# A change to a kernel

A Trainium2 kernel in raw Bass. Each change is traced through the code before it is run; then its result is given, and at the end why.

## The inputs

From the reference program:

~~~python
D_MODEL = 1024
BATCH = 1
SEQ = 512
DEPTH = 2
N_MIXERS = 2
HEAD_DIM_A = 64
DIL_GROUPS = ((128, 1), (512, 4), (2048, 16))
HEADS_PER_GROUP_A = 6
N_HEADS_A = HEADS_PER_GROUP_A * len(DIL_GROUPS)
WIDTH_A = N_HEADS_A * HEAD_DIM_A
N_BUCKETS = 32
T5_MAX_DISTANCE = 1024
N_HEADS_B = 16
QK_NOPE_DIM = 64
QK_ROPE_DIM = 32
V_HEAD_DIM = 64
Q_LORA_RANK = 256
KV_LORA_RANK = 128
WIDTH_B = N_HEADS_B * V_HEAD_DIM
IN_B = Q_LORA_RANK + KV_LORA_RANK + QK_ROPE_DIM + WIDTH_B
ROPE_THETA = 10000.0
Q_BLOCK = 128
DEPTH_A = (DEPTH + N_MIXERS - 1) // N_MIXERS
DEPTH_B = DEPTH // N_MIXERS
DEEPNORM_ALPHA = (2.0 * DEPTH) ** 0.25
DEEPNORM_BETA = (8.0 * DEPTH) ** -0.25
LN_EPS = 1e-5
RMS_EPS = 1e-6
NEG_INF = -1e30
N_META = 16
D_RNN = D_MODEL
LRU_HEADS = 16
LRU_HEAD_DIM = D_RNN // LRU_HEADS
CONV_A = 4
LRU_C = 8.0
D_CONV = D_MODEL
CONV_B = 3
N_GROUPS = 4
EXPERTS_PER_GROUP = 8
N_EXPERTS = N_GROUPS * EXPERTS_PER_GROUP
TOP_K = 2
D_EXPERT = D_MODEL // 2
BLK = 128
def setup_inputs(seed=0):
    out = dict(first_inputs(seed))
    for name, value in second_inputs(seed + 1).items():
        if name != "x":
            out[name + "_2"] = value
    return out
def setup_inputs(seed=0):
    import zlib
    import numpy as np
    out = dict(_drawn_inputs(seed))
    spreads = {}
    factors = {'c': 2.848,
     'rel_bias': 8.0,
     'ada_b': 8.0,
     'a_w_in': 4.845,
     'a_w_out': 6.33,
     'b_w_in': 2.958,
     'b_q_norm': 8.0,
     'b_w_uq': 8.0,
     'b_kv_norm': 8.0,
     'b_w_out': 2.967,
     'lru_conv_b_2': 3.353,
     'lru_b_a_2': 41.419,
     'lru_b_i_2': 21.352,
     'moe_b_group_2': 5.532,
     'moe_b_expert_2': 17.858}
    for name, (base, spread) in spreads.items():
        noise = np.random.default_rng([zlib.crc32(name.encode()), seed]).standard_normal(out[name].shape)
        drawn = base * np.exp(spread * noise) if base else spread * noise
        out[name] = __import__('jax').numpy.asarray(drawn.astype(out[name].dtype))
    for name, factor in factors.items():
        out[name] = (out[name] * factor).astype(out[name].dtype)
    return out
~~~

## The kernel

This version passes the check below. Parts that the changes do not touch are left out, as marked.

~~~python
from contextlib import ExitStack
import numpy as np
import concourse.bass as bass
from concourse import mybir
F32 = mybir.dt.float32
BF16 = mybir.dt.bfloat16
I32 = mybir.dt.int32
U32 = mybir.dt.uint32
ALU = mybir.AluOpType
ACT = mybir.ActivationFunctionType
AX = mybir.AxisListType
P = 128
D = 1024
DC = D // P
S = 512
NT = S // P
META = 16
TM = META + S
# ... lines 19 to 33 left out
NE = 32
NG = 4
EPG = NE // NG
FE = 512
FC = FE // P
CAP = 64
# ... lines 40 to 45 stand in the diff
ALPHA = 4.0 ** 0.25
LN_EPS = 1e-5
RMS_EPS = 1e-6
# ... lines 49 to 57 left out
def constants():
# ... lines 59 to 75 left out
    rot = np.stack([np.concatenate([cos, cos]), np.concatenate([-sin, sin])], axis=1).astype(np.float32)
# ... lines 77 to 79 left out
def expert_stream(l):
    out = [("expert", l, (e, w)) for e in range(FIXED) for w in range(2)] + [("expert", l, (e, 2)) for e in range(FIXED)]
    for e in range(FIXED, NE):
        out += [("expert", l, (e, w)) for w in range(2)] + [("expert", l, (e - 1, 2))] * (e > FIXED)
# ... lines 84 to 102 left out
TURN = {k: n for n, k in enumerate(STREAM)}
def place_slabs():
    slot, use, prev, last, ring_at = [], [], [], {}, 0
    for n, (kind, l, _) in enumerate(STREAM):
        if kind == "expert":
            i = n - TURN[("expert", l, (0, 0))]
            cycle = [(ring_at + j) % RING for j in range(RING)] + list(range(RING, SLABS))
# ... lines 110 to 118 left out
assert 3 * NE % SLABS == 0
# ... lines 120 to 127 left out
HEAVY_AT = tuple(range(FIXED, FIXED + 4 * HEAVY, 4))
def expert_ranks():
    light = iter(range(HEAVY, NE - FIXED))
    return [NE - FIXED + s if s < FIXED else HEAVY_AT.index(s) if s in HEAVY_AT else next(light) for s in range(NE)]
RANK = expert_ranks()
# ... lines 133 to 138 stand in the diff
    j = []
    for i, t in enumerate(order):
        j += [f"{out}_{t}"] + ([f"router{l}_{order[i - 2]}"] if i > 1 else [])
    return j + [f"router{l}_{t}" for t in order[-2:]] + [f"ranks{l}", f"table{l}"]
# ... lines 143 to 169 left out
for _i, (_l, _s) in enumerate(LATE_MODS):
    FILL_A.setdefault(MOD_AT[_i], []).append(f"mod{_l}_{_s}")
# ... lines 172 to 178 left out
assert len(JOB) == len(JOBS)
UNITS_A = [(0, 2 * c + i, n) for c in range(GC) for n in range(NT) for i in range(2)] + \
# ... lines 181 to 187 left out
def build(nc, a, out):
    with ExitStack() as ctx:
        def sb(name, shape, dt=F32):
            return ctx.enter_context(nc.sbuf_tensor(name, shape, dt))
        def sem(name):
            return ctx.enter_context(nc.semaphore(name))
        ring = sb("ring", [P, RING * SLAB])
        arena = sb("arena", [P, 24576])
        lnp = sb("lnp", [P, 2, D])
        gate_b = sb("gate_b", [P, D])
        ident = sb("ident", [P, P])
        ones = sb("ones", [P, P])
        before = sb("before", [P, P], BF16)
# ... lines 201 to 207 left out
        expert_of = arena[:, 24528:24560]
        group_of = sb("group_of", [P, NE])
        negm = sb("negm", [P, GROUPS, NT, HPG])
        den = sb("den", [P, GROUPS, NT, HPG])
        nmax = sb("nmax", [P, 8])
# ... lines 213 to 218 stand in the diff
        over_i = sb("over_i", [1, NOVER + 1], I32)
        gates = sb("gates", [P, 2, 5])
        ps = ctx.enter_context(nc.psum_tensor("ps", [P, 8, 512], F32))
        def at(o, n):
            return arena[:, o:o + n]
        X = at(0, 5 * D).rearrange("p (t d) -> p t d", d=D)
        HT = at(5120, DC * TM).rearrange("p (c t) -> p c t", t=TM)
        R0 = 9344
# ... lines 227 to 231 left out
        pt_a = [at(4608, 512), at(R0 + 14592, 512), lnp[:, 1, 0:512], lnp[:, 1, 512:D]]
        x_first = at(qkv_at[1], NT * D).rearrange("p (t d) -> p t d", d=D)
# ... lines 234 to 239 left out
        rows_t = at(R0 + 12288, S)
        rows_s = at(R0 + 12800, S)
        vB = at(0, NT * D).rearrange("p (t f) -> p t f", f=D)
# ... lines 243 to 259 left out
        tB = at(R0 + 13732, TM)
        xcs = [at(R0 + 8192 + TM * i, TM) for i in range(2)]
        NC_ = S + 2
# ... lines 263 to 272 stand in the diff
        rw = at(R0 + 12288, 2 * DC * 36).rearrange("p (l c n) -> p l c n", l=2, c=DC)
        rb = at(R0 + 12864, 72).rearrange("p (l n) -> p l n", l=2)
        lg = at(R0 + 12936, 5 * 40).rearrange("p (t n) -> p t n", n=40)
# ... lines 276 to 289 left out
        need_i = at(23936 + NE * 6, NE).bitcast(I32)
        rank_i = at(24160, 5 * NE).bitcast(I32).rearrange("p (t n) -> p t n", n=NE)
        row_of = at(R0, 10).rearrange("p (t k) -> p t k", k=2)
# ... lines 293 to 299 stand in the diff
        ovt = at(R0 + 6656, NOVER * NE)[0:1].rearrange("p (j e) -> p j e", e=NE)
        column_no = at(R0 + 14976, P)
        block_no = at(R0 + 15104, NBLK)
        assign_no = at(R0 + 15160, 10)
        part_no = at(R0 + 15170, 1)
        ovf = at(RT + 1250, NOVER + 1)
# ... lines 306 to 315 left out
        x1_d = dram("x1_rows", [S, D])
        h_d = [dram(f"h_rows{l}", [(TM, S)[l], D]) for l in range(2)]
        ya_d = [dram(f"assignment_rows{l}", [2 * (TM, S)[l], D]) for l in range(2)]
# ... lines 319 to 323 left out
        consts_in, numbers_set, hot_ready = sem("consts_in"), sem("numbers_set"), sem("hot_ready")
# ... lines 325 to 344 left out
        fac_in, fac_exp = sem("fac_in"), sem("fac_exp")
        s_ready, root_ready = sem("s_ready"), sem("root_ready")
        lam_a, lam_b = sem("lam_a"), sem("lam_b")
# ... lines 348 to 354 stand in the diff
        zg_ready, gate_done = sem("zg_ready"), sem("gate_done")
        yo_sent = [sem(f"yo_sent{i}") for i in range(2)]
        yin_in = [sem(f"yin_in{t}") for t in range(5)]
        alpha_done, scale_ready = sem("alpha_done"), sem("scale_ready")
        comb_done = sem("comb_done")
        ov = [{n: sem(f"over_{n}{l}") for n in ("w", "x", "xt", "xc", "g", "t", "z", "hs", "tg", "h", "y", "yo", "out")}
# ... lines 361 to 367 left out
        def tokens(tile):
            return slice(0, META) if tile == 4 else slice(META + P * tile, META + P * (tile + 1))
# ... lines 370 to 376 left out
        def taken(eng, name):
            eng.wait_ge(proj_free[JOB[name] % 2], JOB[name] // 2 + 1)
# ... lines 379 to 384 stand in the diff
            eng.wait_ge(proj_done, JOB[name] + 1)
        def backwards(ap):
            dims = [list(x) for x in ap.ap]
            step, n = dims[-1]
            return bass.AP(ap.tensor, ap.offset + step * (n - 1), dims[:-1] + [[-step, n]])
        def spread(ap, at_dim, n):
            dims = [list(x) for x in ap.ap]
            return bass.AP(ap.tensor, ap.offset, dims[:at_dim] + [[0, n]] + dims[at_dim:])
# ... lines 393 to 405 left out
        def consumed(turn):
            kind, l, s = STREAM[turn]
            if kind == "expert":
                at_, w = s
                return (gate_done, gu_ready, y_ready)[w], NBS * l + BLOCKS_TO[at_]
            last = {
                "ada": lambda: f"mod{l}_{s}",
                "win_a": lambda: f"qkv{s[1]}_{(2, 5, 9)[s[0]]}" if s[0] < 3 else f"sgA_{3 * s[1] + 2}",
# ... lines 414 to 417 left out
                "lru_in": lambda: f"{'ux' if s > 1 else 'uy'}_{3 + 4 * (s % 2)}",
                "lru_out": lambda: "outC_3",
                "sc_in": lambda: f"{('bg', 'cg', 'cv')[s[0]]}_{3 + 4 * s[1]}",
# ... lines 421 to 423 left out
        def source(kind, l, s):
# ... lines 425 to 434 left out
            if kind == "win_b":
                lo = (0, 416, 928)[s]
                return cols_(a["b_w_in"][0], lo, (416, 512, 512)[s])
# ... lines 438 to 447 left out
            if kind == "sc_in":
                return cols_(a["sc_w_in_2"][0], D * s[0] + 512 * s[1], 512)
            return rows_(a["sc_w_out_2"][0], 512 * s, 512)
        def expert_source(l, e, w):
            t = a[("moe_w_gate_2", "moe_w_up_2", "moe_w_down_2")[w]][l]
            t = t[bass.ds(e, 1)] if not isinstance(e, int) else t[e:e + 1]
# ... lines 454 to 458 left out
        def expert_slab(turn, w):
            return shaped(turn, DC, FE) if w < 2 else shaped(turn, 2, 2 * D)
# ... lines 461 to 463 left out
        def _(sp):
# ... lines 465 to 469 left out
            def experts(l):
                chosen, first = {}, TURN[("expert", l, (0, 0))]
                for _, _, (at_, w) in expert_stream(l):
                    turn = TURN[("expert", l, (at_, w))]
                    if (at_, w) == (FIXED, 0):
                        sp.wait_ge(order_ready, l + 1)
                    if at_ < FIXED:
                        chosen[at_] = at_
                    elif w == 0:
                        chosen[at_] = sp.value_load(order_i[RANK[at_]:RANK[at_] + 1, 0:1], min_val=0, max_val=NE - 1)
                    if PREV[turn] is not None:
                        sp.wait_ge(*consumed(PREV[turn]))
                    if turn == first + RING:
                        done(sp, f"router{l}_3")
                    if turn == first + RING + 1:
                        sp.wait_ge(*((yT_ready, DC) if l == 0 else (comb_done, COMBINED[(3, 3)] + 1)))
                    sp.dma_start(expert_slab(turn, w), expert_source(l, chosen[at_], w)).then_inc(slab_landed[SLOT[turn]], 16)
                o, base = ov[l], TURN[("expert", l, (0, 0))]
                sp.wait_ge(y_ready, NBS * (l + 1))
                sp.wait_ge(route_ready, l + 1)
                n_over = sp.value_load(over_i[0:1, NOVER:NOVER + 1], min_val=0, max_val=NOVER)
                with sp.If(n_over > 0):
                    for j in range(NOVER):
                        with sp.If(n_over > j):
# ... lines 494 to 496 left out
                            for w in range(3):
                                sp.dma_start(expert_slab(base + w, w), expert_source(l, e, w)).then_inc(o["w"], 16)
# ... lines 499 to 516 left out
        def _(pe):
# ... lines 518 to 561 left out
            def router(l):
                def tile(t):
# ... lines 564 to 567 left out
                    b0, _ = begin(f"router{l}_{t}")
# ... lines 569 to 571 left out
            SPLIT = META + 3 * P
# ... lines 573 to 585 left out
            def feature_major(name, w, cols_, moving, m=P):
                lo = SPLIT if name in started else 0
# ... lines 588 to 605 left out
            def modulation(l, s):
                acc = slab(TURN[("ada", l, s)])[:, 0:512]
                pe.wait_ge(mod_sum, 6 * l + s + 1)
                b0, _ = begin(f"mod{l}_{s}")
# ... lines 610 to 619 left out
            b0, _ = begin("params")
            end(pe.transpose(b0[:, 0:NROWS], prow[0:NROWS, :], ident[0:NROWS, 0:NROWS]))
            b0, _ = begin("taps")
# ... lines 623 to 626 left out
            for g in range(3):
                b0, _ = begin(f"toep{g}")
# ... lines 629 to 634 left out
            def qkv(g, i):
# ... lines 636 to 644 left out
                else:
                    n = i - 6
                    b0, _ = begin(f"qkv{g}_{i}")
# ... lines 648 to 654 left out
            def rows_job(name):
                g = int(name[-1])
                pe.wait_ge(probs_ready, (24, 30, 36)[g])
                b0, _ = begin(name)
# ... lines 659 to 661 left out
            def scores_a(u):
# ... lines 663 to 669 left out
                lo, c = 64 * (h % 2), h // 2
# ... lines 671 to 679 left out
            def width_a(u):
                g, _, n = UNITS_A[u]
# ... lines 682 to 733 left out
            for c in range(9):
                b0, _ = begin(f"fac_{c}")
# ... lines 736 to 752 left out
            b0, _ = begin("rms0")
            end(product(b0, [(ones[:], sgB[:, 0, :]), (ones[:], sgB[:, 1, :])]))
            b0, _ = begin("rms1")
# ... lines 756 to 775 left out
            def qn_kn(h):
                b0, _ = begin(f"qn_{h}")
                end(product(b0[0:QW, :], [(wq[:, k, QW * h:QW * (h + 1)], latB[:, k, :]) for k in range(2)]))
                b0, _ = begin(f"kn_{h}")
# ... lines 780 to 784 left out
            def scores_b(u):
# ... lines 786 to 795 left out
                b = ps[:, 4 + U % 2, :]
                pe.matmul(b, qB[h % 4][0:QW, P * t:P * (t + 1)], kB[h % 4][0:QW, :], start=True, stop=True)\
                  .then_inc(scores_ready, 1)
            def pv_b(u):
# ... lines 800 to 805 left out
                o = ps[:, (7, 3)[pair % 2], P * t:P * (t + 1)]
# ... lines 807 to 828 left out
            parts_b = [(shaped(turns[k // 4], 4, D), k % 4) for k in range(DC)]
# ... lines 830 to 833 left out
            out_and_turn(2, 1, range(NT), lambda t: token_major(f"outB_{t}", t, lambda k: oT_b[:, k, P * t:P * (t + 1)],
                                                                [(shaped(turns[k // 4], 4, D), k % 4) for k in range(DC)]),
                         early=[(f"{n}_0", t, shaped(t, DC, 512), slice(0, P), BOTH)
                                for n, t in (("uy", TURN[("lru_in", 0, 0)]), ("ux", TURN[("lru_in", 0, 2)]))])
            ht_wait(pe, 2)
            def lru_gates(c):
                pe.wait_ge(bd_in[c % 2], 16 * 4 * (c // 2 + 1))
                pe.wait_ge(xc_ready, c + 1)
                for i, name in enumerate(("ra", "ri")):
                    b0, b1 = begin(f"{name}_{c}")
# ... lines 844 to 846 left out
            for c in range(DC):
                for s, name in ((c // 4, "uy"), (2 + c // 4, "ux")):
                    turn = TURN[("lru_in", 0, s)]
                    landed(pe, turn)
                    feature_major(f"{name}_{c}", shaped(turn, DC, 512), slice(P * (c % 4), P * (c % 4 + 1)), BOTH)
# ... lines 852 to 858 left out
            parts_c = [(shaped(turns[k // 4], 4, D), k % 4) for k in range(DC)]
# ... lines 860 to 862 left out
            out_and_turn(3, 2, (4, 0, 1, 2, 3), lambda t: token_major(f"outC_{t}", t, lambda k: yT[:, k, tokens(t)],
                                                                      [(shaped(turns[k // 4], 4, D), k % 4) for k in range(DC)]),
                         router(0), hold=True)
            def route(l):
                tiles = range(5 if l == 0 else 4)
                pe.wait_ge(onehot_ready, l + 1)
                b0, _ = begin(f"ranks{l}")
# ... lines 870 to 872 left out
                b0, _ = begin(f"table{l}")
                n = 2 * len(tiles)
                for i in range(n):
                    r = rows_of(i // 2)
# ... lines 877 to 885 stand in the diff
                    for i in range(2):
                        ins = pe.matmul(ps[CAP * i:CAP * (i + 1), bank_, 256 * j:256 * (j + 1)], rows_t[:, k, :],
                                        w[:, k, 256 * i:256 * (i + 1)], start=k == 0, stop=k == DC - 1)
                return ins
            def turn_hidden(src, bank_):
                for c in range(2):
                    ins = pe.transpose(ps[:, bank_, P * c:P * (c + 1)], src[:, c:256:2], ident[:])
                return ins
            def down(w, hidden, bank_):
                for k in range(FC):
                    for i in range(2):
                        o = D * (k % 2) + 512 * i
# ... lines 898 to 918 stand in the diff
                    pe.wait_ge(hb_ready, B - 1)
                pe.wait_ge(hs_ready, B + 1)
                turn_hidden(hs[B % 2], 4 + B % 2).then_inc(tg_ready, 1)
            def block_out(l, n):
                B = NBS * l + n
                td = TURN[("expert", l, (BLOCKS[n][0], 2))]
# ... lines 925 to 928 left out
                down(expert_slab(td, 2), hb[B % 2], 6 + B % 2).then_inc(y_ready, 1)
            def over_blocks(l):
                o, base = ov[l], TURN[("expert", l, (0, 0))]
                pe.wait_ge(route_ready, l + 1)
                n_over = pe.value_load(over_i[0:1, NOVER:NOVER + 1], min_val=0, max_val=NOVER)
                with pe.If(n_over > 0):
# ... lines 935 to 945 stand in the diff
                            down(expert_slab(base + 2, 2), hb[0], 6).then_inc(o["y"], 1)
                            pe.wait_ge(o["yo"], j + 1)
                        with pe.Else():
                            pe.nop()
                with pe.Else():
                    pe.nop()
# ... lines 952 to 966 stand in the diff
            route(0)
            experts(0)
# ... lines 969 to 971 left out
            start_early([(f"{n}_0", t, shaped(t, DC, 512), slice(0, P), HALVES)
# ... lines 973 to 975 left out
            for c in range(DC):
                for t, name in ((1, "cg"), (2, "cv"), (0, "bg")):
                    turn = TURN[("sc_in", 0, (t, c // 4))]
                    landed(pe, turn)
                    feature_major(f"{name}_{c}", shaped(turn, DC, 512), slice(P * (c % 4), P * (c % 4 + 1)),
# ... lines 981 to 986 left out
            out_and_turn(5, 4, range(NT), lambda t: token_major(f"outD_{t}", t, lambda k: zT[:, k, P * t:P * (t + 1)],
                                                                [(shaped(turns[k // 4], 4, D), k % 4) for k in range(DC)]),
# ... lines 989 to 991 left out
            assert count[0] == len(JOBS)
        GELU_C = float(np.sqrt(2.0 / np.pi))
        ztmp = at(R0 + 13056, D)
# ... lines 995 to 1000 left out
        def SENT(l, par):
            return 16 * ((NBS * (l + 1) + 1 - par) // 2)
        def halves(ap2):
            return ap2.rearrange("p (a b) -> p a b", a=2)
        def job_bank(name, n=512):
            return ps[:, bank(name), 0:n]
        def job_pair(name, n=512):
            return ps[:, bank(name):bank(name) + 2, 0:n]
# ... lines 1009 to 1015 left out
        def _(act):
# ... lines 1017 to 1036 left out
            def turn_copy(k, t):
# ... lines 1038 to 1041 left out
                if k >= 2:
                    ins = act.activation(HT[:, 0:4, tokens(t)], src[:, 0:4 * r].rearrange("p (c t) -> p c t", t=r), ACT.Copy)
# ... lines 1044 to 1087 left out
            def pt_copy(U, pT):
# ... lines 1089 to 1092 left out
                act.activation(pT[U % 4][:, 0:w], ps[:, (6, 1)[U % 2], 0:w], ACT.Copy).then_inc(pt_copied, 1)
            for i in range(10):
                qkv_out(0, i)
            for u in range(NUA + 1):
                if u < NUA:
# ... lines 1098 to 1104 left out
                    else:
                        for n in range(NT):
                            t = slice(P * n, P * (n + 1))
# ... lines 1108 to 1130 left out
            for i in range(4):
                act.activation(kB[i][NOPE:QW, :], krB[0:ROPE, :], ACT.Copy).then_inc(kr_ready, 1)
# ... lines 1133 to 1138 left out
            for t in range(NT):
                done(act, f"vB_{t}")
                free(act.activation(halves(vB[:, t, :]), job_pair(f"vB_{t}"), ACT.Copy), f"vB_{t}")
            def qn_kn_out(h):
                for name, dst, n in ((f"qn_{h}", qB[h % 4], QW), (f"kn_{h}", kB[h % 4], NOPE)):
# ... lines 1144 to 1146 left out
                    free(act.activation(dst[0:n, :], job_bank(name)[0:n, :], ACT.Copy), name)
# ... lines 1148 to 1151 left out
            for u in range(NUB + 2):
                if u < NUB:
# ... lines 1154 to 1156 left out
                    act.activation(scores_sb[U % 3], ps[:, 4 + U % 2, :], ACT.Exp, bias=nmax[:, 4 + U % 4:5 + U % 4],
# ... lines 1158 to 1177 left out
            for c in range(DC):
# ... lines 1179 to 1186 left out
                    act.wait_ge(xc_ready, c)
                free(act.activation(halves(upad[:, 3:TM + 3]), job_pair(f"ux_{c}", 264), ACT.Copy), f"ux_{c}")
                if c:
# ... lines 1190 to 1200 stand in the diff
                    act.wait_ge(hs_ready, B - 1)
                act.activation(zg[B % 2], ps[:, 2 + B % 2, 0:256], ACT.Tanh, scale=0.5).then_inc(tanh_ready, 1)
            def yo_copy(B):
                act.wait_ge(y_ready, B + 1)
                if B >= 2:
# ... lines 1206 to 1219 stand in the diff
                n_over = act.value_load(over_i[0:1, NOVER:NOVER + 1], min_val=0, max_val=NOVER)
                with act.If(n_over > 0):
# ... lines 1222 to 1228 stand in the diff
                            if j == 0:
                                act.wait_ge(yo_sent[0], SENT(l, 0))
                            else:
                                act.wait_ge(o["out"], 16 * j)
                            act.activation(yo[0], ps[:, 6, :], ACT.Copy).then_inc(o["yo"], 1)
# ... lines 1234 to 1244 left out
            for c in range(DC):
# ... lines 1246 to 1248 left out
                free(act.activation(halves(cgs[c % 2]), job_pair(f"cg_{c}", 257), ACT.Copy), f"cg_{c}")
# ... lines 1250 to 1255 left out
        def _(vec):
# ... lines 1257 to 1295 left out
            def modulation(l, s):
                name = f"mod{l}_{s}"
# ... lines 1298 to 1329 left out
            def logits(l):
                def tile(t):
                    r, name = rows_of(t), f"router{l}_{t}"
# ... lines 1333 to 1580 left out
            for c in range(DC):
# ... lines 1582 to 1589 left out
                xc = xcs[c % 2]
                step(vec.tensor_scalar(xc, upad[:, 0:TM], col("conv_w", c), col("conv_b", c), ALU.mult, ALU.add))
                for k in range(1, 4):
                    ins = vec.scalar_tensor_tensor(xc, upad[:, k:TM + k], col("conv_w", 8 * k + c), xc, ALU.mult, ALU.add)
# ... lines 1594 to 1602 left out
            def route(l):
# ... lines 1604 to 1653 left out
                mark(vec.tensor_scalar(need_i, load, float(CAP - 1), None, ALU.add))
# ... lines 1655 to 1657 left out
                mark(vec.tensor_scalar(need_i, need_i, 6, None, ALU.arith_shift_right))
                mark(vec.tensor_scalar(ci, ci, 6, None, ALU.arith_shift_right))
                settle()
                mark(vec.tensor_reduce(rank, compared, AX.X, ALU.add))
# ... lines 1662 to 1668 stand in the diff
                free(vec.scalar_tensor_tensor(A, T_, float(-CAP), c, ALU.mult, ALU.add), name)
                taken(vec, name)
                settle()
                mark(vec.tensor_reduce(cnt[0:NE, 0, 0:1], key[0:NE], AX.X, ALU.add))
                mark(vec.tensor_tensor(need, need, heavy, ALU.subtract))
                mark(vec.scalar_tensor_tensor(over_at, heavy, float(1 - NBS), base_of, ALU.add, ALU.add))
# ... lines 1675 to 1692 left out
                for i in range(2 * nt):
                    t, k = i // 2, i % 2
                    mark(vec.tensor_scalar(row_hot[:, i, :], column_no, row_of[:, t, k:k + 1], None, ALU.is_equal))
                    vec.tensor_scalar(block_hot[:, i, :], block_no, block_of[:, t, k:k + 1], assign_no[:, i:i + 1],
                                      ALU.is_equal, ALU.mult).then_inc(hot_ready, 1)
                name = f"table{l}"
                done(vec, name)
                step(vec.tensor_scalar(emptied, job_bank(name, NBLK), 0.0, float(EMPTY), ALU.is_equal, ALU.mult))
                free(vec.scalar_tensor_tensor(emptied, job_bank(name, NBLK), -1.0, emptied, ALU.add, ALU.add), name)
# ... lines 1702 to 1709 stand in the diff
                step(vec.tensor_scalar(ovf[0:1, 0:NOVER], ovf[0:1, 0:NOVER], float(NE - 1), None, ALU.min))
                vec.tensor_copy(over_i[0:1, :], ovf[0:1, :]).then_inc(route_ready, 1)
            def turned_hidden(bank_):
                return ps[:, bank_, 0:256].rearrange("p (c h t) -> p h c t", c=2, h=2)
            def hidden(B):
                vec.wait_ge(tanh_ready, B + 1)
                z, b = zg[B % 2], 2 + B % 2
                vec.scalar_tensor_tensor(z, z, 1.0, ps[:, b, 0:256], ALU.add, ALU.mult).then_inc(zg_ready, 1)
# ... lines 1718 to 1720 left out
                vec.scalar_tensor_tensor(hs[B % 2], z, 0.5, ps[:, b, 256:512], ALU.mult, ALU.mult).then_inc(hs_ready, 1)
# ... lines 1722 to 1726 left out
            def experts(l):
                for n in range(NBS):
                    if n == 2:
                        alpha(l)
                    hidden(NBS * l + n)
                    hidden_copy(NBS * l + n)
                o = ov[l]
                n_over = vec.value_load(over_i[0:1, NOVER:NOVER + 1], min_val=0, max_val=NOVER)
                vec.wait_ge(y_ready, NBS * (l + 1))
                with vec.If(n_over > 0):
                    for j in range(NOVER):
                        with vec.If(n_over > j):
                            vec.wait_ge(o["t"], j + 1)
                            vec.scalar_tensor_tensor(zg[0], zg[0], 1.0, ps[:, 2, 0:256], ALU.add, ALU.mult).then_inc(o["z"], 1)
                            vec.wait_ge(o["z"], j + 1)
                            vec.scalar_tensor_tensor(hs[0], zg[0], 0.5, ps[:, 2, 256:512], ALU.mult, ALU.mult).then_inc(o["hs"], 1)
                            vec.wait_ge(o["tg"], j + 1)
# ... lines 1744 to 1787 left out
        def _(pool):
# ... lines 1789 to 1794 left out
            mark(pool.memset(ident[:], 0.0))
# ... lines 1796 to 1798 left out
            pool.affine_select(out=ident[:], in_=ident[:], compare_op=ALU.not_equal, fill=1.0, base=0,
                               pattern=[[-1, P]], channel_multiplier=1).then_inc(pool_set, 1)
            pool.memset(ones_h[:], 1.0).then_inc(pool_set, 1)
            pool.affine_select(out=before[:], in_=before[:], compare_op=ALU.is_gt, fill=0.0, base=0,
                               pattern=[[1, P]], channel_multiplier=-1).then_inc(pool_set, 1)
# ... lines 1804 to 1806 left out
            mark(pool.iota(expert_of[:], pattern=[[1, NE]], base=0, channel_multiplier=0, allow_small_or_imprecise_dtypes=True))
            mark(pool.iota(key_bias[:], pattern=[[-1, NE]], base=NE - 1, channel_multiplier=0, allow_small_or_imprecise_dtypes=True))
            mark(pool.memset(upper[:], 0.0))
            settle()
            for e in range(FIXED):
                mark(pool.memset(key_bias[:, e:e + 1], -1e6 * (e + 1)))
                settle()
            mark(pool.memset(upper[CAP:P, :], 1.0))
            settle()
            mark(pool.iota(group_of[:], pattern=[[1, NG], [0, EPG]], base=0, channel_multiplier=0, allow_small_or_imprecise_dtypes=True))
# ... lines 1817 to 1821 left out
            pool.dma_start(bias0, bass.AP(bvec.tensor, 0, [[1, P], [1536, HPG], [1, 384]])).then_inc(toep_in, 16)
            for g in (1, 2):
                pool.dma_start(bias12[g - 1], bass.AP(bvec.tensor, 512 * g + P, [[1, P], [1536, HPG], [1, P]])).then_inc(toep_in, 16)
            LNP = [(a["ln_g"][0], a["ln_b"][0]), (a["ln_g"][1], a["ln_b"][1])] + [
                (a["ln_g_2"][l, i], a["ln_b_2"][l, i]) for l in range(2) for i in range(2)]
            def load_lnp(l):
                for i in range(2):
                    v = LNP[l][i]
                    pool.dma_start(lnp[:, i, :], bass.AP(v.tensor, v.offset, [[0, P], [1, D]])).then_inc(lnp_in, 16)
# ... lines 1831 to 1865 left out
            def load_bd(c):
                if c >= 2:
                    done(pool, f"ri_{c - 2}")
                for i, w in enumerate((a["lru_w_a_2"], a["lru_w_i_2"])):
                    for h in range(2):
                        s = slice(64 * h, 64 * h + 64)
# ... lines 1872 to 1879 left out
            load_lnp(2)
            for c in range(2, DC):
                load_bd(c)
# ... lines 1883 to 1890 stand in the diff
                .then_inc(numbers_set, 1)
            for l in range(2):
                pool.dma_start(rw[:, l, :, 0:NG], a["moe_w_group_2"][l].rearrange("(c p) n -> p c n", p=P)).then_inc(rw_in, 16)
                pool.dma_start(rw[:, l, :, NG:36], a["moe_w_expert_2"][l].rearrange("(c p) n -> p c n", p=P)).then_inc(rw_in, 16)
                vg, ve = a["moe_b_group_2"][l], a["moe_b_expert_2"][l]
                pool.dma_start(rb[:, l, 0:NG], bass.AP(vg.tensor, vg.offset, [[0, P], [1, NG]])).then_inc(rw_in, 16)
                pool.dma_start(rb[:, l, NG:36], bass.AP(ve.tensor, ve.offset, [[0, P], [1, NE]])).then_inc(rw_in, 16)
# ... lines 1898 to 1929 stand in the diff
                pool.wait_ge(route_ready, l + 1)
                n_over = pool.value_load(over_i[0:1, NOVER:NOVER + 1], min_val=0, max_val=NOVER)
# ... lines 1932 to 1938 stand in the diff
                        with pool.Else():
                            pool.nop()
                with pool.Else():
# ... lines 1942 to 1973 left out
def kernel(**inputs):
# ... lines 1975 to 1986 left out
    out = nc.dram_tensor("out_0_dram", (1, S, D), F32, kind="ExternalOutput").ap()
# ... lines 1988 to 1990 left out
~~~

## The check

Each version is built for the chip and then run in the instruction-level simulator with its race detector on. The run must end, and the outputs must be finite and agree with the reference within bounds. A version can fail by a data race, a semaphore race, a deadlock, NaN or inf, wrong values, a read of memory that it has not written, or a refusal by the build. The simulator fills memory that was never written with NaN and refuses most reads of bytes that still belong to an earlier tile.

## Change 1, to the kernel above

~~~diff
--- before.py
+++ after.py
@@ -40,6 +40,7 @@
 HEAVY = 7
 FIXED = 2
 NBS = NE + HEAVY
+NPR = (NBS + 1) // 2
 NOVER = 16
 NBLK = NBS + NOVER
 EMPTY = 1 << 20
@@ -133,6 +134,8 @@
 def expert_blocks():
     return [(s, RANK[s] + min(RANK[s], HEAVY) + i) for s in range(NE) for i in range(1 + (RANK[s] < HEAVY))]
 BLOCKS = expert_blocks()
+assert [c for _, c in BLOCKS] == [NBS - FIXED + i for i in range(FIXED)] + [c for g in range(HEAVY) for c in (
+    2 * g, 2 * g + 1, *range(2 * HEAVY + 3 * g, 2 * HEAVY + 3 * g + 3))] + list(range(5 * HEAVY, NBS - FIXED))
 BLOCKS_TO = [sum(s <= t for s, _ in BLOCKS) for t in range(NE)]
 assert len(BLOCKS) == NBS and sorted(c for _, c in BLOCKS) == list(range(NBS))
 def with_router(out, l, order):
@@ -213,6 +216,7 @@
         dsum = sb("dsum", [P, 8])
         slot_tok = arena[:, 23760:23760 + NBLK].bitcast(I32)
         half_id = arena[:, 23824:23824 + NBLK].bitcast(I32)
+        pair_tok = arena[:, 23880:23880 + NPR].bitcast(I32)
         key_bias = sb("key_bias", [P, NE])
         upper = sb("upper", [P, 1])
         order_i = mod[0:NE].rearrange("p l n -> p (l n)")[:, 0:1].bitcast(I32)
@@ -263,10 +267,10 @@
         zT = at(R0, DC * S).rearrange("p (c t) -> p c t", t=S)
         zpad = [at(R0 + 4224 + 528 * i, NC_) for i in range(2)]
         cgs = [at(R0 + 5280 + 528 * i, NC_) for i in range(2)]
-        xe = [at(R0 + D * i, D) for i in range(4)]
-        xeT = [at(R0 + 4096 + 512 * i, 512).rearrange("p (c t) -> p c t", t=CAP) for i in range(2)]
-        zg = [at(R0 + 5120 + 256 * i, 256) for i in range(2)]
-        hs = [at(R0 + 5632 + 256 * i, 256) for i in range(2)]
+        xe = [at(R0 + D * i, D) for i in range(3)]
+        xeT = [at(R0 + 4096 + 1024 * i, 1024).rearrange("p (c t) -> p c t", t=P) for i in range(2)]
+        zg = [at(R0 + 3072 + 256 * i, 256) for i in range(2)]
+        hs = [at(R0 + 3584 + 256 * i, 256) for i in range(2)]
         hb = [at(R0 + 6144 + 256 * i, 256).rearrange("p (c h t) -> p h c t", c=2, h=2) for i in range(2)]
         yo = [at(R0 + 7168 + 512 * i, 512) for i in range(2)]
         yin = [at(R0 + 2 * D * i, 2 * D).rearrange("p (k d) -> p k d", k=2) for i in range(5)]
@@ -293,7 +297,7 @@
         block_of = at(R0 + 16, 10).rearrange("p (t k) -> p t k", k=2)
         picked = at(R0 + 32, 2 * 5 * NE).rearrange("p (k t n) -> p k t n", k=2, n=NE)
         blk = at(R0 + 352, 5 * NE).rearrange("p (t n) -> p t n", n=NE)
-        emptied = at(R0 + 512, NBLK)
+        emptied = at(R0 + 7168, NBLK)
         row_hot = at(R0 + 576, 10 * P).rearrange("p (i r) -> p i r", r=P)
         compared = at(R0 + 576, NE * NE).rearrange("p (a b) -> p a b", b=NE)
         block_hot = at(R0 + 1856, 10 * NBLK).rearrange("p (i b) -> p i b", b=NBLK)
@@ -348,7 +352,7 @@
         rw_in, h_out = sem("rw_in"), sem("h_out")
         pg_in, pg_exp, onehot_ready, tok_ready = (sem(n) for n in ("pg_in", "pg_exp", "onehot_ready", "tok_ready"))
         order_ready = sem("order_ready")
-        xe_landed = [sem(f"xe_landed{i}") for i in range(4)]
+        xe_landed = [sem(f"xe_landed{i}") for i in range(3)]
         xt_done, xet_copied = sem("xt_done"), sem("xet_copied")
         gu_ready, tanh_ready, hs_ready, tg_ready, hb_ready, y_ready, yo_ready = (
             sem(n) for n in ("gu_ready", "tanh_ready", "hs_ready", "tg_ready", "hb_ready", "y_ready", "yo_ready"))
@@ -379,6 +383,10 @@
         def ht_wait(eng, k):
             for h in range(2):
                 eng.wait_ge(turn_copied[h], TURNED[(k, 3)] + 1)
+        def pair_rows(j):
+            return P if 2 * j + 1 < NBS else CAP
+        def turned_pair(n):
+            return ps[:, 0:2, :].rearrange("p b (c t) -> p (b c) t", t=P)[:, :, 0:n]
         def turn_bank(n, h):
             return ps[:, 4 + 2 * (n % 2) + h, :]
         def done(eng, name):
@@ -877,9 +885,10 @@
                     pe.wait_ge(hot_ready, (0, 10)[l] + i + 1)
                     ins = pe.matmul(b0[:, 0:NBLK], row_hot[0:r, i, :], block_hot[0:r, i, :], start=i == 0, stop=i == n - 1)
                 end(ins)
-            def turn_rows(rows, bank_):
+            def turn_rows(rows, n):
                 for c in range(DC):
-                    ins = pe.transpose(ps[:, bank_, CAP * c:CAP * (c + 1)], rows[0:CAP, c:D:DC], ident[0:CAP, 0:CAP])
+                    o = P * (c % 4)
+                    ins = pe.transpose(ps[:, c // 4, o:o + n], rows[0:n, c:D:DC], ident[0:n, 0:n])
                 return ins
             def wide(w, j, rows_t, bank_):
                 for k in range(DC):
@@ -898,21 +907,24 @@
                         ins = pe.matmul(ps[CAP * i:CAP * (i + 1), bank_, :], hidden[:, k // 2, k % 2, :], w[:, k // 2, o:o + 512],
                                         start=k == 0, stop=k == FC - 1)
                 return ins
-            def turn_slots(B):
-                pe.wait_ge(xe_landed[B % 4], 16 * (B // 4 + 1))
-                if B >= 2:
-                    pe.wait_ge(xet_copied, B - 1)
-                turn_rows(xe[B % 4], B % 2).then_inc(xt_done, 1)
+            def turn_pair(l, j):
+                J = NPR * l + j
+                pe.wait_ge(xe_landed[J % 3], 16 * (J // 3 + 1))
+                if J:
+                    pe.wait_ge(xet_copied, J)
+                turn_rows(xe[J % 3], pair_rows(j)).then_inc(xt_done, 1)
             def block_in(l, n):
                 B = NBS * l + n
                 tg, tu = (TURN[("expert", l, (BLOCKS[n][0], w))] for w in range(2))
-                pe.wait_ge(xet_copied, B + 1)
+                J = NPR * l + n // 2
+                rows_t = xeT[J % 2][:, :, CAP * (n % 2):CAP * (n % 2 + 1)]
+                pe.wait_ge(xet_copied, J + 1)
                 if B >= 2:
                     pe.wait_ge(hs_ready, B - 1)
                 landed(pe, tg)
-                wide(expert_slab(tg, 0), 0, xeT[B % 2], 2 + B % 2).then_inc(gate_done, 1)
+                wide(expert_slab(tg, 0), 0, rows_t, 2 + B % 2).then_inc(gate_done, 1)
                 landed(pe, tu)
-                wide(expert_slab(tu, 1), 1, xeT[B % 2], 2 + B % 2).then_inc(gu_ready, 1)
+                wide(expert_slab(tu, 1), 1, rows_t, 2 + B % 2).then_inc(gu_ready, 1)
             def block_turn(l, n):
                 B = NBS * l + n
                 if B >= 2:
@@ -935,11 +947,11 @@
                     for j in range(NOVER):
                         with pe.If(n_over > j):
                             pe.wait_ge(o["x"], 16 * (j + 1))
-                            turn_rows(xe[0], 0).then_inc(o["xt"], 1)
+                            turn_rows(xe[0], CAP).then_inc(o["xt"], 1)
                             pe.wait_ge(o["xc"], j + 1)
                             pe.wait_ge(o["w"], 48 * (j + 1))
-                            wide(expert_slab(base, 0), 0, xeT[0], 2)
-                            wide(expert_slab(base + 1, 1), 1, xeT[0], 2).then_inc(o["g"], 1)
+                            wide(expert_slab(base, 0), 0, xeT[0][:, :, 0:CAP], 2)
+                            wide(expert_slab(base + 1, 1), 1, xeT[0][:, :, 0:CAP], 2).then_inc(o["g"], 1)
                             pe.wait_ge(o["hs"], j + 1)
                             turn_hidden(hs[0], 4).then_inc(o["tg"], 1)
                             pe.wait_ge(o["h"], j + 1)
@@ -952,15 +964,15 @@
             def experts(l):
                 pe.wait_ge(proj_free[0], (count[0] + 1) // 2)
                 pe.wait_ge(proj_free[1], count[0] // 2)
-                turn_slots(NBS * l)
-                turn_slots(NBS * l + 1)
+                turn_pair(l, 0)
+                turn_pair(l, 1)
                 for n in range(NBS):
                     block_in(l, n)
                     if n:
                         block_out(l, n - 1)
                     block_turn(l, n)
-                    if n + 2 < NBS:
-                        turn_slots(NBS * l + n + 2)
+                    if n % 2 and n + 3 < NBS:
+                        turn_pair(l, (n + 3) // 2)
                 block_out(l, NBS - 1)
                 pe.wait_ge(yo_ready, NBS * (l + 1))
                 over_blocks(l)
@@ -1190,11 +1202,12 @@
                     lru_decay(c - 1)
             lru_decay(7)
             normed_and_turned(3, 2, (4, 0, 1, 2, 3))
-            def xet_copy(B):
-                act.wait_ge(xt_done, B + 1)
-                if B >= 2:
-                    act.wait_ge(gu_ready, B - 1)
-                act.activation(xeT[B % 2], ps[:, B % 2, :].rearrange("p (c t) -> p c t", t=CAP), ACT.Copy).then_inc(xet_copied, 1)
+            def xet_copy(l, j):
+                J, n = NPR * l + j, pair_rows(j)
+                act.wait_ge(xt_done, J + 1)
+                if J >= 2:
+                    act.wait_ge(gu_ready, NBS * l + max(0, 2 * j - 2))
+                act.activation(xeT[J % 2][:, :, 0:n], turned_pair(n), ACT.Copy).then_inc(xet_copied, 1)
             def gate_tanh(B):
                 act.wait_ge(gu_ready, B + 1)
                 if B >= 2:
@@ -1206,14 +1219,15 @@
                     act.wait_ge(yo_sent[B % 2], 16 * (B // 2))
                 act.activation(yo[B % 2], ps[:, 6 + B % 2, :], ACT.Copy).then_inc(yo_ready, 1)
             def experts(l):
-                xet_copy(NBS * l)
-                xet_copy(NBS * l + 1)
+                xet_copy(l, 0)
+                xet_copy(l, 1)
                 for B in range(NBS * l, NBS * (l + 1)):
                     gate_tanh(B)
                     if B > NBS * l:
                         yo_copy(B - 1)
-                    if B + 2 < NBS * (l + 1):
-                        xet_copy(B + 2)
+                    n = B - NBS * l
+                    if n % 2 and n + 3 < NBS:
+                        xet_copy(l, (n + 3) // 2)
                 yo_copy(NBS * (l + 1) - 1)
                 o = ov[l]
                 act.wait_ge(route_ready, l + 1)
@@ -1222,7 +1236,7 @@
                     for j in range(NOVER):
                         with act.If(n_over > j):
                             act.wait_ge(o["xt"], j + 1)
-                            act.activation(xeT[0], ps[:, 0, :].rearrange("p (c t) -> p c t", t=CAP), ACT.Copy).then_inc(o["xc"], 1)
+                            act.activation(xeT[0][:, :, 0:CAP], turned_pair(CAP), ACT.Copy).then_inc(o["xc"], 1)
                             act.wait_ge(o["g"], j + 1)
                             act.activation(zg[0], ps[:, 2, 0:256], ACT.Tanh, scale=0.5).then_inc(o["t"], 1)
                             act.wait_ge(o["y"], j + 1)
@@ -1662,7 +1676,7 @@
                 mark(vec.tensor_copy(T_, ci))
                 mark(vec.tensor_copy(need, need_i))
                 settle()
-                vec.wait_ge(numbers_set, 4)
+                vec.wait_ge(numbers_set, 8)
                 mark(vec.scalar_tensor_tensor(key[0:NE], rank[0:NE], part_no[0:NE], expert_of[0:NE], ALU.is_equal, ALU.mult))
                 mark(vec.tensor_scalar(heavy, rank, float(HEAVY), None, ALU.is_lt))
                 mark(vec.scalar_tensor_tensor(base_of, rank, float(HEAVY), rank, ALU.min, ALU.add))
@@ -1702,8 +1716,11 @@
                 taken(vec, name)
                 mark(vec.tensor_copy(slot_tok, emptied))
                 settle()
-                vec.tensor_scalar(slot_tok, slot_tok, 1, None, ALU.arith_shift_right).then_inc(tok_ready, 1)
+                lo, hi = slice(0, CAP), slice(CAP, P)
+                vec.tensor_scalar(pair_tok[lo], slot_tok[lo, 0:NBS:2], 1, None, ALU.arith_shift_right).then_inc(tok_ready, 1)
+                vec.tensor_scalar(pair_tok[hi, 0:NBS // 2], slot_tok[hi, 1:NBS:2], 1, None, ALU.arith_shift_right).then_inc(tok_ready, 1)
                 vec.tensor_scalar(half_id, emptied, 2.0, upper[:, 0:1], ALU.mult, ALU.add).then_inc(tok_ready, 1)
+                vec.tensor_scalar(slot_tok[lo, NBS:NBLK], slot_tok[lo, NBS:NBLK], 1, None, ALU.arith_shift_right).then_inc(tok_ready, 1)
                 step(vec.tensor_tensor(ovt, spread(cnt[0:1, 2, :], 1, NOVER), spread(expert_of[0:1, 0:NOVER], 2, NE), ALU.is_le))
                 mark(vec.tensor_copy(ovf[0:1, NOVER:NOVER + 1], cnt[0:1, 2, NE - 1:NE]))
                 step(vec.tensor_reduce(ovf[0:1, 0:NOVER], ovt, AX.X, ALU.add))
@@ -1883,8 +1900,15 @@
             pool.wait_ge(yT_ready, DC)
             pool.iota(column_no, pattern=[[0, 2], [1, CAP]], base=0, channel_multiplier=0, allow_small_or_imprecise_dtypes=True)\
                 .then_inc(numbers_set, 1)
-            pool.iota(block_no, pattern=[[1, NBLK]], base=0, channel_multiplier=0, allow_small_or_imprecise_dtypes=True)\
-                .then_inc(numbers_set, 1)
+            fives = block_no[:, FIXED:FIXED + 5 * HEAVY].rearrange("p (g j) -> p g j", j=5)
+            lights = NE - FIXED - HEAVY
+            for at_, pattern, first in ((block_no[:, 0:FIXED], [[1, FIXED]], NBS - FIXED),
+                                        (fives[:, :, 0:2], [[2, HEAVY], [1, 2]], 0),
+                                        (fives[:, :, 2:5], [[3, HEAVY], [1, 3]], 2 * HEAVY),
+                                        (block_no[:, FIXED + 5 * HEAVY:NBS], [[1, lights - 3 * HEAVY]], 5 * HEAVY),
+                                        (block_no[:, NBS:NBLK], [[1, NOVER]], NBS)):
+                pool.iota(at_, pattern=pattern, base=first, channel_multiplier=0, allow_small_or_imprecise_dtypes=True)\
+                    .then_inc(numbers_set, 1)
             pool.iota(assign_no, pattern=[[2 * P, 5], [1, 2]], base=1, channel_multiplier=2, allow_small_or_imprecise_dtypes=True)\
                 .then_inc(numbers_set, 1)
             pool.iota(part_no, pattern=[[0, 1]], base=0, channel_multiplier=1, allow_small_or_imprecise_dtypes=True)\
@@ -1898,32 +1922,35 @@
             def rows_out(l, t):
                 r0 = P * t
                 pool.dma_start(h_d[l][r0:r0 + rows_of(t), :], X[0:rows_of(t), t, :]).then_inc(h_out, 16)
-            def gather_rows(l, column, to):
-                return pool.indirect_dma_start(out=to[0:CAP], out_offset=None, in_=h_d[l],
-                                               in_offset=bass.IndirectOffsetOnAxis(ap=slot_tok[0:CAP, column:column + 1], axis=0),
+            def gather_rows(l, rows, to):
+                return pool.indirect_dma_start(out=to, out_offset=None, in_=h_d[l],
+                                               in_offset=bass.IndirectOffsetOnAxis(ap=rows, axis=0),
                                                bounds_check=(TM if l == 0 else S) - 1, oob_is_err=False)
             def scatter_rows(l, column, of):
                 return pool.indirect_dma_start(out=ya_half[l],
                                                out_offset=bass.IndirectOffsetOnAxis(ap=half_id[:, column:column + 1], axis=0),
                                                in_=of, in_offset=None, bounds_check=4 * (TM if l == 0 else S) - 1, oob_is_err=False)
-            def gather(l, n):
-                B = NBS * l + n
-                if B >= 4:
-                    pool.wait_ge(xt_done, B - 3)
-                gather_rows(l, BLOCKS[n][1], xe[B % 4]).then_inc(xe_landed[B % 4], 16)
+            def gather(l, j):
+                J, n = NPR * l + j, pair_rows(j)
+                if J >= 3:
+                    pool.wait_ge(xt_done, J - 2)
+                gather_rows(l, pair_tok[0:n, j:j + 1], xe[J % 3][0:n]).then_inc(xe_landed[J % 3], 16)
             def scatter(l, n):
                 B = NBS * l + n
                 pool.wait_ge(yo_ready, B + 1)
-                scatter_rows(l, BLOCKS[n][1], yo[B % 2]).then_inc(yo_sent[B % 2], 16)
+                scatter_rows(l, n, yo[B % 2]).then_inc(yo_sent[B % 2], 16)
             def experts(l):
-                pool.wait_ge(tok_ready, 2 * l + 2)
+                pool.wait_ge(tok_ready, 4 * l + 2)
                 pool.wait_ge(h_out, 16 * (5 if l == 0 else 9))
-                for n in range(4):
-                    gather(l, n)
+                for j in range(3):
+                    gather(l, j)
+                pool.wait_ge(tok_ready, 4 * l + 4)
+                gather(l, 3)
+                gather(l, 4)
                 for n in range(NBS):
                     scatter(l, n)
-                    if n + 4 < NBS:
-                        gather(l, n + 4)
+                    if n % 2 and (n + 9) // 2 < NPR:
+                        gather(l, (n + 9) // 2)
                 for par in range(2):
                     pool.wait_ge(yo_sent[par], SENT(l, par))
                 o = ov[l]
@@ -1932,7 +1959,7 @@
                 with pool.If(n_over > 0):
                     for j in range(NOVER):
                         with pool.If(n_over > j):
-                            gather_rows(l, NBS + j, xe[0]).then_inc(o["x"], 16)
+                            gather_rows(l, slot_tok[0:CAP, NBS + j:NBS + j + 1], xe[0][0:CAP]).then_inc(o["x"], 16)
                             pool.wait_ge(o["yo"], j + 1)
                             scatter_rows(l, NBS + j, yo[0]).then_inc(o["out"], 16)
                             pool.wait_ge(o["out"], 16 * (j + 1))
~~~

### Trace

1. Hunks in order.
- NPR = (39+1)//2 = 20.
- A new assert on the block order.
- `pair_tok` at arena 23880..23900.
- `xe` goes from 4 to 3 buffers, `xeT` is 1024 wide, and `zg` and `hs` move.
- `emptied` moves to R0+7168.
- Three `xe_landed` semaphores.
- Helpers `pair_rows` and `turned_pair`.
- `turn_rows` writes PSUM banks 0 and 1.
- PE `turn_pair`, `block_in`, overflow and `experts`.
- ACT `xet_copy`, `experts` and overflow.
- Vector waits `numbers_set` 8, and its token tail changes.
- Pool writes `block_no` with five iotas, and its gather, scatter, `experts` and overflow change.

2. The assert. HEAVY_AT is 2, 6, ..., 26. Slots 0 and 1 have ranks 30 and 31, giving codes 37, 38. Slot 2 gives 0, 1; slots 3..5 (ranks 7..9) give 14, 15, 16; slot 6 gives 2, 3. After seven groups the light ranks reach 27, so slots 30 and 31 give 35, 36. This equals the asserted list, 2+35+2 = 39 entries, so the builder does not stop here.

3. Do the iotas write that same list? `block_no[:, 0:2]` from 37; `fives[:, :, 0:2]` is 2g+j; `fives[:, :, 2:5]` is 14+3g+j; columns 37..38 use `lights - 3 * HEAVY` = 23−21 = 2 from 35; columns 39..54 from 39. All 55 columns are filled, ending at R0+15159, below `assign_no` at R0+15160. Increments: 1+5+1+1 = 8, matching `vec.wait_ge(numbers_set, 8)`. Table column n therefore now belongs to block n, so `scatter_rows(l, n, ...)` replaces `BLOCKS[n][1]` consistently. Overflow columns keep their codes.

4. Space. `xe` 0..3072, `zg` 3072..3584, `hs` 3584..4096, `xeT` 4096..6144, `hb` 6144..6656, `yo` 7168..8192 (all from R0): no overlap. `ovt` is 6656..7168 and `emptied` 7168..7223: adjacent only. `half_id` ends at 23879 and `pair_tok` ends at 23900, below `need_i`'s base 23936. Some names near there are on left-out lines; no printed one overlaps.

5. Token tail. Row r of a column is repeated on partition 64+r, because `column_no` has pattern `[[0, 2], [1, CAP]]`. `slot_tok[lo, 0:NBS:2]` has 20 columns and fills `pair_tok[lo]`; `slot_tok[hi, 1:NBS:2]` has 19, matching `NBS // 2`. So partition 64+r of column j is row r of block 2j+1, on its own partitions. Each input and output starts in the same quadrant. The integer shift has the operand kind of the removed line. The read follows `mark` and `settle()` on the copy. Overflow columns are shifted in place, and those columns are not read by the pair lines.

6. Do the `tok_ready` counts fit? pair lo, pair hi, `half_id` and the overflow shift each carry `.then_inc(tok_ready, 1)`: four a layer. Pool waits 4l+2 and 4l+4, namely 2, 4, then 6, 8. All increments are Vector's, whose queue the Trainium skill's PSUM page calls strict FIFO, so 2 means both pair halves. Scatters come after 4, hence after `half_id`.

7. Pool may start gathers into `xe` while `half_id` still reads `emptied`. The old place R0+512 would lie inside `xe[0]`; the new one lies in `yo[0]`. ACT writes `yo[0]` only after `y_ready` 1. The PE queue puts that after `pe.wait_ge(hs_ready, B + 1)`, raised by Vector behind `half_id`. `row_hot` and `block_hot` also lie under `xe`; their PE reads end before `done(vec, name)` for the table. Ordered.

8. Gather slots. J=3 reuses `xe[0]` and waits `xt_done` 1; J=4 waits 2. In the loop, scatter 1 precedes gather 5, which waits `xt_done` 3. PE turns pair 2 at the end of block 1, before `block_out(l, 1)`, so scatter 1 already implies it. In the middle, scatter 15 precedes gather 12 (`xt_done` 10); pair 9 was turned at block 15. The last is n=29, pair 19. In layer 1, J=20..22 wait 18, 19, 20, all reached. `xe_landed[J % 3]` gets its next 16 only after PE consumed the previous one, so two DMAs never share it in flight. Does PE ever wait for a gather behind its own scatter? Pair 5 is turned at block 7 while its gather follows scatter 1: no cycle.

9. PSUM. `turn_rows` puts c=0..3 in bank 0 and 4..7 in bank 1, at 128·(c%4), n ≤ 128 columns: 512 fp32, one bank each. The banks are single-buffered: `pe.wait_ge(xet_copied, J)` holds pair J until copy J−1 is finished. ACT reads only banks 0 and 1 there, through `turned_pair`; b stride 512 equals 4·128, so (b c) merges. For pair 19, `pair_rows` is 64 and both the transpose and copy use 64. Projections after the layer follow `block_in` 38, which waited `xet_copied` for pair 19. The entry waits on `proj_free` stand.

10. `xeT` reuse. Copy j waits `gu_ready` NBS·l + 2j−2, which covers blocks 2j−4 and 2j−3, the readers of pair j−2. j=2: 2; j=19: 36. Layer 1: j=0 and j=1 wait 39, i.e. all of layer 0. ACT calls copy 2 after B=1 when `gu_ready` is at least 2; PE turns pair 2 after block 1 with `xet_copied` ≥ 2 already issued. `block_in` 4 waits 3. The calls end at n=35 on both engines, pair 19. No cycle.

11. `block_in` takes `xeT[J % 2][:, :, 64*(n%2):...]`, so `rows_t[:, k, :]` is a [128, 64] stationary operand at partition 0, outputs still at 0 and 64: legal and the right block.

12. Skipped rows. Empty slots have out-of-bounds offsets, so `xe` keeps old bytes, now also on partitions 64..127, and those enter an identity transpose. Might some be unwritten? `row_hot` writes R0+576..1856 on all partitions. In layer 1 `zT` is a 128-partition buffer over 0..4096, and `xe` already holds rows. In layer 0 the earlier owners of the remaining columns stand on left-out lines, so this stays a residual risk without a printed failure.

13. Overflow. It gathers `slot_tok[0:CAP, NBS+j]` after `route_ready`, raised by a later Vector instruction, and Pool has passed `tok_ready` 4l+4. `turn_rows(xe[0], CAP)`, `turned_pair(CAP)` and `xeT[0][:, :, 0:CAP]` agree, chained by `o["x"]`, `o["xt"]`, `o["xc"]`.

14. Weighing. No printed line gives a fault. The riskiest new access is the single-buffered pair in banks 0 and 1, closed by `pe.wait_ge(xet_copied, J)`; next is the early gather beside `half_id`, closed by moving `emptied`. What remains is stale upper-partition data in layer 0. The forecast is a pass.

Verdict before the run: it passes the check (chance of passing: 85 in 100).

### Result

The version passed the check. It also gave the right result on a Trainium2 chip.

## Why change 1 passed

A near version failed with a data race:

~~~text
RaceCondition: Single-core race (core 0)
WRITE(arena) without proper synchronization with prior op READ(arena) which is DVE instruction #931, but this WRITE is only synchronized with DVE instructions through #930.
Prior Instruction I-16114 : DVE TensorScalarPtr out=[dt.int32@arena_set+23824:[[24576, 128], [1, 55]]] in=[dt.float32@arena_set+12416:[[24576, 128], [1, 55]], 2, dt.float32@upper_set:[[1, 128], [1, 1]]] op0=AluOpType.mult reverse0=False op1=AluOpType.add reverse1=False apply_transpose=False is_tensor_scalar_addr=False is_scalar_tensor_tensor=False is_tensor_tensor_scan=False negate_second_output=False  update:S[tok_ready]++1
[cut]
~~~

From that version to this one:

~~~diff
--- before.py
+++ after.py
@@ -298,5 +298,5 @@
         picked = at(R0 + 32, 2 * 5 * NE).rearrange("p (k t n) -> p k t n", k=2, n=NE)
         blk = at(R0 + 352, 5 * NE).rearrange("p (t n) -> p t n", n=NE)
-        emptied = at(R0 + 3072, NBLK)
+        emptied = at(R0 + 7168, NBLK)
         row_hot = at(R0 + 576, 10 * P).rearrange("p (i r) -> p i r", r=P)
         compared = at(R0 + 576, NE * NE).rearrange("p (a b) -> p a b", b=NE)
~~~

The riskiest point is Pool starting gathers at `tok_ready` 4l+2, before `half_id` has finished reading `emptied`. Whatever writes over `emptied` must therefore be ordered behind that read by another path.

At `emptied = at(R0 + 7168, NBLK)` the tile lies in `yo[0]`. ACT writes `yo[0]` in layer 0 after `act.wait_ge(y_ready, B + 1)`. PE reaches that down product only after `pe.wait_ge(hs_ready, B + 1)`, and Vector raises `hs_ready` later in its queue than `half_id`. In layer 1 block 40, which uses `yo[0]`, has the same chain.

The near version put `emptied` at R0+3072 = 9344+3072 = 12416, the address in the message, which is the start of `zg[0]`. DVE #931 is the `half_id` instruction. The write's line is cut; it is likely the Tanh into `zg[0]`. For block 0 that Tanh waits only on `gu_ready`, whose chain runs back through PE, the gather and `tok_ready` 2. That fits "through #930", the second pair write.

The deciding rule, an ordering between the read and a later overwrite, comes from the message and the code's waits. The pass was seen in the simulator and on the chip; no chip run of the near version is shown.

The trace in hindsight. The forecast was right. Step 7 decided it: it asked what writes over `emptied` while `half_id` reads it, and closed the question with `hs_ready` before `y_ready`. Step 14's "closed by moving `emptied`" is incomplete: the near version also moved it out of `xe`, and raced; the `hs_ready` chain is what closes it. In step 4, "`need_i`'s base 23936" is false: `need_i` starts at 23936+192 = 24128; the space conclusion stands. Step 7 names only the layer 0 value, `y_ready` 1; in layer 1 `yo[0]` is first written by block 40. Step 12 rested on left-out lines; the pass settles its doubt about unwritten bytes for the simulator run, and the chip's right result is separate evidence.

To carry over. When a change lets a consumer start on an earlier semaphore count, check every buffer that shares bytes with an operand still being read after that count, and require a wait chain from that read to each overwriting instruction.
